# A change to a kernel

A Trainium2 kernel in Tile for eight cores. Each change is traced through the code before it is run; then its result is given, and at the end why.

## The inputs

From the reference program:

~~~python
D_MODEL = 1024
BATCH = 1
SEQ = 256
DEPTH = 1
DEC_BATCH = 1
DEC_SEQ = 1024
PAST_LEN = 128
N_ATTN_HEADS = 8
N_KV_HEADS = 2
ATTN_HEAD_DIM = 64
WINDOW = 128
ATTN_BLOCK = 128
ROPE_THETA = 10000.0
N_GLA_HEADS = 4
GLA_KEY_DIM = 64
GLA_VALUE_DIM = 128
GLA_GATE_RANK = 16
GLA_GATE_NORMALIZER = 16.0
GLA_CHUNK = 64
D_FF = 2816
EPS = 1e-6
ATTN_Q = N_ATTN_HEADS * ATTN_HEAD_DIM
ATTN_KV = N_KV_HEADS * ATTN_HEAD_DIM
GLA_QK = N_GLA_HEADS * GLA_KEY_DIM
GLA_V = N_GLA_HEADS * GLA_VALUE_DIM
MIX_WIDTH = ATTN_Q + GLA_V
IN_SPLIT_OFFSETS = [ATTN_Q, ATTN_Q + ATTN_KV, ATTN_Q + 2 * ATTN_KV, ATTN_Q + 2 * ATTN_KV + GLA_QK, ATTN_Q + 2 * ATTN_KV + 2 * GLA_QK, ATTN_Q + 2 * ATTN_KV + 2 * GLA_QK + GLA_V, ATTN_Q + 2 * ATTN_KV + 2 * GLA_QK + 2 * GLA_V, ATTN_Q + 2 * ATTN_KV + 2 * GLA_QK + 2 * GLA_V + GLA_GATE_RANK]
IN_PROJ_WIDTH = ATTN_Q + 2 * ATTN_KV + 2 * GLA_QK + 2 * GLA_V + 2 * GLA_GATE_RANK
kernel_name = 'hymba_swa_gla_macaron_encoder'
def setup_float32(seed: int = 0) -> dict:
    key = jax.random.key(0)
    ks = jax.random.split(key, 24)
    f32 = jnp.float32
    def w(k, shape, fan_in):
        return jax.random.normal(k, shape, f32) * (fan_in ** -0.5)
    def gain(k, shape):
        return 1.0 + 0.01 * jax.random.normal(k, shape, f32)
    return {
        'x_prompt': jax.random.normal(ks[0], (BATCH, SEQ, D_MODEL), f32),
        'x_sample': jax.random.normal(ks[1], (DEC_BATCH, DEC_SEQ, D_MODEL), f32),
        'norm_ffn1': gain(ks[2], (DEPTH, D_MODEL)),
        'w_ffn1_gate': w(ks[3], (DEPTH, D_MODEL, D_FF), D_MODEL),
        'w_ffn1_up': w(ks[4], (DEPTH, D_MODEL, D_FF), D_MODEL),
        'w_ffn1_down': w(ks[5], (DEPTH, D_FF, D_MODEL), D_FF),
        'norm_mix': gain(ks[6], (DEPTH, D_MODEL)),
        'w_in': w(ks[7], (DEPTH, D_MODEL, IN_PROJ_WIDTH), D_MODEL),
        'attn_sink': 0.5 * jax.random.normal(ks[8], (DEPTH, N_ATTN_HEADS), f32),
        'w_gla_decay_fwd': w(ks[9], (DEPTH, GLA_GATE_RANK, GLA_QK), GLA_GATE_RANK),
        'b_gla_decay_fwd': 0.1 * jax.random.normal(ks[10], (DEPTH, GLA_QK), f32),
        'w_gla_decay_bwd': w(ks[11], (DEPTH, GLA_GATE_RANK, GLA_QK), GLA_GATE_RANK),
        'b_gla_decay_bwd': 0.1 * jax.random.normal(ks[12], (DEPTH, GLA_QK), f32),
        'gla_out_norm': gain(ks[13], (DEPTH, GLA_VALUE_DIM)),
        'w_out': w(ks[14], (DEPTH, MIX_WIDTH, D_MODEL), MIX_WIDTH),
        'norm_ffn2': gain(ks[15], (DEPTH, D_MODEL)),
        'w_ffn2_gate': w(ks[16], (DEPTH, D_MODEL, D_FF), D_MODEL),
        'w_ffn2_up': w(ks[17], (DEPTH, D_MODEL, D_FF), D_MODEL),
        'w_ffn2_down': w(ks[18], (DEPTH, D_FF, D_MODEL), D_FF),
        'norm_final': gain(ks[19], (D_MODEL,)),
    }
def setup_float32(seed=0):
    import zlib
    import numpy as np
    out = dict(_drawn_inputs(seed))
    spreads = {}
    factors = {'norm_ffn1': 8.0,
     'norm_mix': 6.739,
     'attn_sink': 8.0,
     'b_gla_decay_fwd': 4.622,
     'b_gla_decay_bwd': 4.784,
     'gla_out_norm': 8.0,
     'norm_ffn2': 8.0,
     'norm_final': 5.676}
    for name, (base, spread) in spreads.items():
        noise = np.random.default_rng([zlib.crc32(name.encode()), seed]).standard_normal(out[name].shape)
        drawn = base * np.exp(spread * noise) if base else spread * noise
        out[name] = __import__('jax').numpy.asarray(drawn.astype(out[name].dtype))
    for name, factor in factors.items():
        out[name] = (out[name] * factor).astype(out[name].dtype)
    return out
def setup_inputs():
    return {k: jnp.asarray(v).astype(jnp.bfloat16) for k, v in setup_float32(0).items()}
~~~

## The kernel

This version passes the check below. Parts that the changes do not touch are left out, as marked.

~~~python
from contextlib import ExitStack
import numpy as np
import ml_dtypes
from concourse import bass, mybir
from concourse.libnrt import (
    PhysicalAddress,
    get_dma_mask_from_physical,
    logical_to_physical_core_id,
)
BF = mybir.dt.bfloat16
F32 = mybir.dt.float32
I32 = mybir.dt.int32
AF = mybir.ActivationFunctionType
OP = mybir.AluOpType
PE = mybir.EngineType.PE
ACT = mybir.EngineType.Activation
SP = mybir.EngineType.SP
POOL = mybir.EngineType.Pool
NT = 320
ARMS = 128
EPS = 1e-6
SUBS = ((128, 192), (0, 128))
BLK = ((0, 128), (128, 128), (256, 64))
# ... lines 24 to 95 left out
NWARM = 24
def kernel(tc, ins, outs):
    nc = tc.nc
    V, S, G, T, D = nc.vector, nc.scalar, nc.gpsimd, nc.tensor, nc.sync
# ... lines 100 to 102 left out
    def arm_peer(arm, lg):
        pp = logical_to_physical_core_id(lg, arm.node_id_4, trn_type="TRN2")
        pa = PhysicalAddress.from_phys(pp)
        mask = get_dma_mask_from_physical(arm.pa.phys, pp)
        return dict(pid=pa.pnc, routing_id=pa.rid, dma_engine_mask=mask)
    def incs(arm, src, dst):
        a = logical_to_physical_core_id(src, arm.node_id_4, trn_type="TRN2")
        b = logical_to_physical_core_id(dst, arm.node_id_4, trn_type="TRN2")
        return bin(get_dma_mask_from_physical(a, b)).count("1")
    with ExitStack() as es:
        sb = es.enter_context(tc.sbuf_pool(name="sb", bufs=1))
        wk = es.enter_context(tc.sbuf_pool(name="wk", bufs=2))
        pg = es.enter_context(tc.psum_pool(name="pg", bufs=2))
        pb = es.enter_context(tc.psum_pool(name="pb", bufs=4))
        def bank(name, dt=F32):
            return pb.tile([128, 512 if dt == F32 else 1024], dt, name=name, tag="b")
        def dbank(name):
            return pg.tile([128, 2, 512], F32, name=name, tag="gu")
# ... lines 121 to 123 left out
        def st(shape, dt, name, tag=None, til=None):
            a, b = ph[0], ph[0] if til is None else til
            size = int(np.prod(shape[1:])) * (4 if dt == F32 else 2)
            size = -(-size // 32) * 32
            if tag in tags:
                off = tags[tag]
            else:
                off = 0
                for o, e in sorted((o, e) for o, e, x, y in placed if x <= b and a <= y):
                    if off + size <= o:
                        break
                    off = max(off, e)
                if tag:
                    tags[tag] = off
            placed.append((off, off + size, a, b))
            return sb.tile(shape, dt, name=name, tag=name, offset=off)
        def wt(shape, dt, name, tag):
            return wk.tile(shape, dt, name=name, tag=tag)
        last_mm = [None]
        def keep(t, n):
            for i in range(n):
                T.matmul(t[:, 1, 320:512], lhsT=ones[:], rhs=xm[:, i % 8, 0:192], start=True, stop=True)
        def keep2(t, n):
            for i in range(n):
                T.matmul(t[:, 1, 384:512], lhsT=ones[:], rhs=ones[:], start=True, stop=True)
        def mm(out, lhsT, rhs, start, stop):
            last_mm[0] = T.matmul(out, lhsT=lhsT, rhs=rhs, start=start, stop=stop)
        def bc(ap, n):
            return ap.unsqueeze(1).to_broadcast([ap.shape[0], n, ap.shape[1]])
# ... lines 153 to 155 left out
        YP = ((0, 512), (512, 384), (896, 128))
        r3e = [st([128, w], BF, f"r3e_{i}", til=9) for i, (_, w) in enumerate(YP)]
        rk = st([128, 3, NT], BF, "rk", til=9)
        rdc = st([128, 3, 4], F32, "rdc", til=9)
# ... lines 160 to 169 left out
        def pair_sends(pairs):
            js = [(sems.pop(), dst, src) for dst, src in pairs]
            for arm in tc.SwitchCoreId([POOL], n=ARMS):
                peer = dict(
                    pid=arm.pa.pnc ^ 1,
                    routing_id=arm.pa.rid,
                    dma_engine_mask=get_dma_mask_from_physical(arm.pa.phys, arm.pa.phys ^ 1),
                )
                for sem, dst, src in js:
                    cc.remote_dma(dst, src, remote_sem=sem, **peer)
            return [lambda sem=sem, dst=dst: cc.wait_inc(sem, 16, acquire=[dst]) for sem, dst, src in js]
        def pair_send(dst, src):
            return pair_sends([(dst, src)])[0]
# ... lines 183 to 190 left out
        def rows8(nm):
            return ins[nm][:].flatten().rearrange("(a b) -> a b", b=128)
# ... lines 193 to 195 left out
        S.dma_start(out=idt[:], in_=tabs["cst"][:, 0:128])
        G.dma_start(out=grow1[:], in_=rows8("norm_ffn1"))
        D.dma_start(out=xp[:], in_=ins["x_prompt"][0, :, :])
        S.dma_start(out=xs[1][:], in_=ins["x_sample"][0, 128:256, :])
        S.preload_act_table_set("natural_log_exp_and_others")
        FC = ((0, 2), (2, 4), (4, 6), (6, 8), (8, 10), (10, 11))
        def make_gu(i, til):
            wg, wu, loads = [], [], []
            for c, (a, b) in enumerate(FC):
                for lst, nm in ((wg, "gate"), (wu, "up")):
                    lst.append(st([128, 8, (b - a) * 128], BF, f"w{i}{nm}{c}", tag=f"w{nm}{c}", til=til))
            for c, (a, b) in enumerate(FC):
                for lst, nm in ((wg, "gate"), (wu, "up")):
                    src = ins[f"w_ffn{i}_{nm}"][0].rearrange("(k p) f -> p k f", p=128)
# ... lines 210 to 212 left out
            def gate(k, f):
                c = [j for j, (a, b) in enumerate(FC) if a <= f < b][0]
                o = (f - FC[c][0]) * 128
                return wg[c][:, k, o : o + 128], wu[c][:, k, o : o + 128]
            return gate, loads
        def make_d(i, til):
            wd = [st([128, 1024], BF, f"w{i}d{k}", til=til) for k in range(11)]
            loads = [(wd[k][:], ins[f"w_ffn{i}_down"][0, k * 128 : k * 128 + 128, :]) for k in range(11)]
            return wd, loads
# ... lines 222 to 227 left out
        one = st([128, 1], F32, "one", til=9)
# ... lines 229 to 244 left out
        WK, WKS, WV, WGQ, WGK, WQ, WGG = 32, 160, 288, 608, 736, 864, 1120
        D.dma_start(out=win[:, :, 0:32], in_=w_in[:, :, 2304:2336])
        D.dma_start(out=win[:, :, 32:96], in_=w_in[:, :, bass.ds(par * 64 + 512, 64)])
        for i, nm in enumerate(("norm_mix", "norm_ffn2", "norm_final")):
            D.dma_start(out=grow[8 * i : 8 * i + 8, :], in_=rows8(nm))
        D.dma_start(out=grow[24:25, :], in_=ins["gla_out_norm"][:, :])
# ... lines 251 to 280 left out
        def pump(n):
            for o, i in late[:n]:
                d = D.dma_start(out=o, in_=i)
                tc.add_manual_dep(
                    d.ins,
                    last_mm[0].ins.name,
                    mybir.DependencyInfo(mybir.DependencyClass.Sync, mybir.DependencyReason.DATA),
                    reason="paced weight load",
                )
            del late[:n]
# ... lines 291 to 297 left out
        def warmup(n):
            for i in range(n):
                T.matmul(warm[:, i % 2, 0:128], lhsT=ones[:], rhs=ones[:], start=True, stop=True)
# ... lines 301 to 325 left out
        def rstat(ss, n, name, scale):
            ln = wt([128, NT], F32, "ln", "t1")
            S.activation(ln[:, 0:n], ss, AF.Ln, bias=eps[:], scale=scale)
            r = st([128, n], F32, name, til=ph[0] + (ph[0] == 3))
            S.activation(r[:], ln[:, 0:n], AF.Exp, scale=-0.5)
            return r
        ph[0] = 1
        h1 = st([128, 11, NT], BF, "h1", til=2)
        def gu1(gu, f, w):
            for k in range(8):
                mm(gu[:, w, 0:NT], gate1(k, f)[w], xg[:, k, :], k == 0, k == 7)
        def act1(gu, f):
            tmp = wt([128, 2, NT], BF, "gutmp", "t1")
            V.tensor_tensor(out=tmp[:], in0=gu[:, :, 0:NT], in1=bc(R1[:], 2), op=OP.mult)
            sl = wt([128, NT], BF, "slt", "t2")
            S.activation(sl[:], tmp[:, 0, :], AF.Silu)
            V.tensor_tensor(out=h1[:, f, :], in0=tmp[:, 1, :], in1=sl[:], op=OP.mult)
# ... lines 343 to 348 left out
        R1 = rstat(ss[:, 0:NT], NT, "R1", 1.0 / 1024)
        S.preload_act_table_set("silu_and_others")
        gu1(g01[0], 0, 1)
        act1(g01[0], 0)
        gu1(g01[1], 1, 1)
        act1(g01[1], 1)
        for f in range(2, 11):
# ... lines 356 to 358 left out
            act1(gu, f)
        S.preload_act_table_set("natural_log_exp_and_others")
        ph[0] = 2
        x1 = st([128, 8, NT], F32, "x1", til=9)
# ... lines 363 to 367 left out
        def down1(dn, m, ks):
            for k in ks:
                mm(dn[:, 0:NT], wd1[k][:, 128 * m : 128 * m + 128], h1[:, k, :], k == 0, k == 10)
                if m in (2, 4) and k == 4:
                    pump(2)
        def down1_out(dn, m):
            S.activation(s1[:, m, :], dn[:, 0:NT], AF.Copy, scale=0.5)
            V.scalar_tensor_tensor(
                out=x1[:, m, :], in0=dn[:, 0:NT], scalar=0.5, in1=xT[:, m, :], op0=OP.mult, op1=OP.add
            )
        def recv1(a, b):
            for m in range(a, b):
                V.tensor_tensor(out=x1[:, m, :], in0=x1[:, m, :], in1=r1[:, m, :], op=OP.add)
                if m not in XA:
                    V.tensor_scalar(out=xm[:, m, :], in0=x1[:, m, :], scalar1=gmix[:, m : m + 1], scalar2=None, op0=OP.mult)
        XA = ()
        def sq1(a, b):
            for m in range(a, b):
                if m in XA:
                    S.activation(xm[:, m, :], x1[:, m, :], AF.Copy, scale=gmix[:, m : m + 1])
                S.activation(xmq[:, m, :], x1[:, m, :], AF.Square)
        PIECES = ((0, 2), (2, 4), (4, 6), (6, 7), (7, 8))
# ... lines 390 to 396 left out
        gpb = bank("gpb")
        for pi, (a, b) in enumerate(PIECES[1:], 1):
            for m in range(a, b):
                dn = bank("dn")
# ... lines 401 to 423 left out
        ORD = ((2, 1, 0), (0, 1, 2))
        C = st([128, 4, 3], F32, "C")
# ... lines 426 to 437 left out
        R = rstat(ss[:, 0:NT], NT, "Rm", 1.0 / 1024)
# ... lines 439 to 445 left out
        def ring(dst, src, half=False):
            sem = sems.pop()
            for arm in tc.SwitchCoreId([POOL], n=ARMS):
                lg = arm.logical
                base, r = lg - lg % 8, lg % 8
                g, p = r // 2, r % 2
                for j in range(3):
                    to = (g + 3 - j) % 4
                    part = (src[:, 0:256] if to > g else src[:, 256:512]) if half else src[:]
                    cc.remote_dma(dst[:, j, :], part, remote_sem=sem, **arm_peer(arm, base + 2 * to + p))
                tot = sum(incs(arm, base + 2 * ((g + j) % 4) + p, lg) for j in (1, 2, 3))
                cc.wait_inc(sem, tot, acquire=[dst[:]])
        ring(rk, kr)
        pump(1)
        nm = st([128, 10], F32, "nm", til=5)
        den = st([128, 10], F32, "den", til=5)
# ... lines 462 to 464 left out
        def kpiece(b, j):
            i = b - 1 + j
            if i < 0:
                return rk[:, 2, 128:256], rv[2][:, 64:128]
            if i > 1:
                return rk[:, 0, 0:128], rv[0][:, 0:64]
            return kr[:, 128 * i : 128 * i + 128], va[:, i, :]
        JO = (0, 2, 1)
        def scores(b, hs):
            us_ = []
            for h in hs:
                e64 = slice(64 * (h % 2), 64 * (h % 2) + 64)
                sp = bank("sp")
                mm(sp[:, 0:256], ident, amask[:, 256 * b : 256 * b + 256], True, False)
                mm(sp[:, 384:385], ident, sinkb[:, h : h + 1], False, False)
                order = [1, 2, 0] if b == 0 else [0, 1, 2]
                for x, j in enumerate(order):
                    mm(
                        sp[:, 128 * JO[j] : 128 * JO[j] + 128], qr[e64, h // 2, 128 * b : 128 * b + 128], kpiece(b, j)[0][e64, :],
                        False, x == 2,
                    )
                us_.append((4 * b + h, sp))
            return us_
        def pscores():
            us_ = []
            for hp in range(2):
                sp = bank("sp")
                mm(sp[:, 64:256], ident, amask[:, 512:704], True, False)
                mm(sp[:, 256:257], ident, sinkb[:, 8 + hp : 9 + hp], False, False)
                for e in range(2):
                    e64 = slice(64 * e, 64 * e + 64)
                    for s in range(4):
                        rhs = kr[e64, 256:320] if s == 0 else rk[e64, s - 1, 256:320]
                        mm(sp[e64, 64 * s : 64 * s + 64], qr[e64, hp, 256:320], rhs, False, s == 3)
                us_.append((8 + hp, sp))
            return us_
        def smax(units, w):
            for u, sp in units:
                V.tensor_reduce(out=nm[:, u : u + 1], in_=sp[:, 0 : w + 1], axis=mybir.AxisListType.X, op=OP.max, negate=True)
        def sexp(units, w):
            ps = []
            for u, sp in units:
                p_ = st([128, 386], BF, f"p_{u}", tag=f"p_{u % 4}{u // 8}", til=5)
                S.activation(p_[:, 0 : w + 1], sp[:, 0 : w + 1], AF.Exp, bias=nm[:, u : u + 1], accum_out=den[:, u : u + 1])
                ps.append((u, p_))
            return ps
        def snorm(ps, eng=V):
            u0, u1 = ps[0][0], ps[-1][0] + 1
            V.reciprocal(rden[:, u0:u1], den[:, u0:u1])
            out = []
            for u, p_ in ps:
                rd = st([128, 128], BF, f"rd_{u}", tag=f"rd_{u % 4}{u // 8}", til=5)
                eng.tensor_scalar(out=rd[:], in0=ident, scalar1=rden[:, u : u + 1], scalar2=None, op0=OP.mult)
                out.append((p_, rd))
            return out
        def probs(b, hs, ps):
            pts = []
            for h, (p_, rd) in zip(hs, ps):
                tp = bank("ptp")
                for j in range(3):
                    mm(tp[:, 128 * j : 128 * j + 128], p_[:, 128 * JO[j] : 128 * JO[j] + 128], rd[:], True, True)
                pt = st([128, 384], BF, f"pt{b}{h}", tag=f"pt{h}", til=5)
                if b == 0 and h % 2:
                    S.copy(out=pt[:], in_=tp[:, 0:384])
                else:
                    V.tensor_copy(out=pt[:], in_=tp[:, 0:384])
                pts.append(pt)
            return pts
        def attend(b, pts, out):
            for h in range(4):
                e, hp = h % 2, h // 2
                for j in range(3):
                    mm(out[64 * e : 64 * e + 64, hp, :], kpiece(b, j)[1], pts[h][:, 128 * j : 128 * j + 128], j == 0, j == 2)
            (V.tensor_copy if b else S.copy)(out=oma[:, :, 128 * b : 128 * b + 128], in_=out)
# ... lines 539 to 552 left out
        def pattend(pts):
            for hp in range(2):
                for e in range(2):
                    for s in range(4):
                        vv = va[0:64, 2, :] if s == 0 else rv[s - 1][0:64, 128:192]
                        mm(
                            oT[64 * e : 64 * e + 64, hp, 256:320], vv, pts[hp][:, 128 * s + 64 * e : 128 * s + 64 * e + 64], s == 0, s == 3
                        )
            V.tensor_copy(out=oma[:, :, 256:320], in_=oT[:, :, 256:320])
        dq = dbank("dq")
        def qproj(j):
            for k in range(8):
                mm(dq[:, j, 0:NT], win[:, k, WQ + 128 * j : WQ + 128 * j + 128], xm[:, k, :], k == 0, k == 7)
        qproj(0)
        pump(1)
        sn = bank("sn")
        for i, (o, n) in enumerate(BLK):
            mm(sn[0:n, i : i + 1], R[0:1, o : o + n], one[0:1, 0:1], True, True)
        z01, z2 = bank("z01"), bank("z2")
        for i, (o, n) in enumerate(BLK):
            dst = z01[:, 256 * i : 256 * i + 256] if i < 2 else z2[0:64, 0:256]
            mm(dst, rT[:, o : o + n], wdec[:], True, True)
        qproj(1)
        pump(1)
        la = st([128, 3, 256], BF, "la")
        zz = ((z01, 0, 128, 512), (z2, 2, 64, 256))
# ... lines 579 to 597 left out
        for j, w in ((0, WGQ), (1, WGK)):
            for k in range(8):
                mm(dg[:, j, 0:NT], win[:, k, w : w + 128], xm[:, k, :], k == 0, k == 7)
            pump(1)
            if j == 0:
                qp = dbank("qp")
# ... lines 604 to 608 left out
        V.tensor_tensor(out=qr[:], in0=qc[:], in1=qs[:], op=OP.add)
        gqk = st([128, 2, NT], BF, "gqk")
        V.tensor_tensor(out=gqk[:], in0=dg[:, :, 0:NT], in1=bc(R[:], 2), op=OP.mult)
        def vblock(i):
            o, n = BLK[i]
            dvi = bank("dvi")
            for k in range(8):
                mm(dvi[0:n, 0:320], xm[:, k, o : o + n], win[:, k, WV : WV + 320], k == 0, k == 7)
            return dvi
        def vout(i, dvi):
            n = BLK[i][1]
            S.activation(gv[0:n, i, :], dvi[0:n, 64:320], AF.Copy, scale=rn[0:n, i : i + 1])
            V.tensor_scalar(out=va[0:n, i, :], in0=dvi[0:n, 0:64], scalar1=rn[0:n, i : i + 1], scalar2=None, op0=OP.mult)
        cb = dbank("cb")
        for i, (o, n) in enumerate(BLK):
            for d in range(2):
                tri = cst[:, 512 + 128 * d : 640 + 128 * d] if i < 2 else cst[0:64, 768 + 64 * d : 832 + 64 * d]
                ext = cst[:, 896:898] if i < 2 else cst[0:64, 898:900]
                lh = la[0:n, i, 128 * d : 128 * d + 128]
                mm(cb[:, d, o : o + n], lh, tri, True, True)
                mm(cb[:, d, 320 + 2 * i : 322 + 2 * i], lh, ext, True, True)
        sc = st([128, 2, 6], F32, "sc")
        S.activation(sc[:], cb[:, :, 320:326], AF.Exp)
        e2 = wt([128, 2, NT], BF, "e2", "t1")
        S.activation(e2[:], cb[:, :, 0:NT], AF.Exp, scale=-1.0)
        e1 = wt([128, 2, NT], BF, "e1", "t1")
        S.activation(e1[:], cb[:, :, 0:NT], AF.Exp, bias=ln8[:])
        dv0 = vblock(0)
        pump(1)
        vout(0, dv0)
        dt_ = st([128, 2, 3], F32, "dt")
        scv = sc[:].rearrange("p d (a b) -> p d a b", b=2)
        V.tensor_tensor(out=dt_[:], in0=scv[:, :, :, 0], in1=scv[:, :, :, 1], op=OP.mult)
        sdc = st([128, 4], F32, "sdc")
        gsd = sdc[:].rearrange("p (a b) -> p a b", b=2)
        V.tensor_tensor(out=gsd[:, :, 0:1], in0=dt_[:, :, 0:1], in1=dt_[:, :, 1:2], op=OP.mult)
        V.tensor_copy(out=gsd[:, :, 1:2], in_=dt_[:, :, 2:3])
        ring(rdc, sdc)
        ke = st([128, 2, NT], BF, "ke")
        V.tensor_tensor(out=ke[:], in0=bc(gqk[:, 1, :], 2), in1=e2[:], op=OP.mult)
        dsc = st([128, 8, 128], BF, "dsc")
        scf = st([128, 2], F32, "scf")
        for d in range(2):
            V.tensor_tensor(out=scf[:, d : d + 1], in0=sc[:, d, 2 * d + 1 - d : 2 * d + 2 - d], in1=dt_[:, d, 1 - d : 2 - d], op=OP.mult)
        for i in range(3):
            for d in range(2):
                (G if i == 1 else V).tensor_scalar(
                    out=dsc[:, 2 * i + d, :], in0=ident, scalar1=sc[:, d, 2 * i + 1 - d : 2 * i + 2 - d], scalar2=None, op0=OP.mult
                )
        for d in range(2):
            V.tensor_scalar(out=dsc[:, 6 + d, :], in0=ident, scalar1=scf[:, d : d + 1], scalar2=None, op0=OP.mult)
        qe = st([128, 2, NT], BF, "qe")
        V.tensor_tensor(out=qe[:], in0=bc(gqk[:, 0, :], 2), in1=e1[:], op=OP.mult)
        vout(1, vblock(1))
        pump(2)
        kn = st([128, 8, 128], BF, "kn")
        ktp = [bank("ktpa"), bank("ktpb")]
        for c in range(8):
            i2, d = (c // 2, c % 2) if c < 6 else (c - 6, c - 6)
            pos = (0, 1, 2, 3, 6, 7, 4, 5)[c]
            o2, n2 = BLK[i2]
            mm(ktp[pos // 4][0:n2, 128 * (pos % 4) : 128 * (pos % 4) + 128], ke[:, d, o2 : o2 + n2], dsc[:, c, :], True, True)
        S.copy(out=kn[:, 0:4, :].rearrange("p a b -> p (a b)"), in_=ktp[0][:])
        V.tensor_copy(out=kn[:, 4:6, :].rearrange("p a b -> p (a b)"), in_=ktp[1][:, 0:256])
        V.tensor_copy(out=kn[0:64, 6:8, :].rearrange("p a b -> p (a b)"), in_=ktp[1][0:64, 256:512])
        kd = st([128, 2], F32, "kd")
        V.tensor_tensor(out=kd[:, 0:1], in0=sc[:, 0, 2:3], in1=dt_[:, 0, 0:1], op=OP.mult)
        V.tensor_tensor(out=kd[:, 1:2], in0=sc[:, 1, 1:2], in1=dt_[:, 1, 1:2], op=OP.mult)
        vout(2, vblock(2))
        pump(1)
        sc1 = scores(1, (0, 1))
        smax(sc1, 384)
        gmask = bc(cst[:, 1024:1280], 2)
        am = [st([128, 4, 128], BF, f"am{h}") for h in range(2)]
        aps = dbank("ap")
        for h in range(2):
            for i in range(2):
                for d in range(2):
                    c = (2 * i + d) * 128
                    o = 128 * i
                    mm(
                        aps[:, h, c : c + 128], ke[64 * h : 64 * h + 64, d, o : o + 128], qe[64 * h : 64 * h + 64, d, o : o + 128], True, True
                    )
        us, up = bank("us"), bank("up")
        def ustate(dst, parts):
            for h in range(2):
                for x, (c, i) in enumerate(parts):
                    n = BLK[i][1]
                    mm(
                        dst[64 * h : 64 * h + 64, :], kn[0:n, c, 64 * h : 64 * h + 64],
                        gv[0:n, i, 128 * h : 128 * h + 128], x == 0, x == len(parts) - 1,
                    )
        ustate(us[:, 0:128], ((4, 0), (2, 1)))
        ustate(us[:, 256:384], ((5, 1), (1, 0)))
        ustate(us[:, 128:256], ((6, 2),))
        ustate(us[:, 384:512], ((7, 2),))
        ustate(up[:, 0:128], ((0, 0),))
        ustate(up[:, 128:256], ((3, 1),))
        S.copy(out=gs[:], in_=us[:])
        ring(gr, gs, half=True)
        ring(rvt, va[:].rearrange("p a b -> p (a b)"))
        for h in range(2):
            V.tensor_tensor(
                out=am[h][:].rearrange("p (a b) c -> p a (b c)", a=2),
                in0=aps[:, h, :].rearrange("p (a c) -> p a c", a=2), in1=gmask, op=OP.mult,
            )
        Us = st([128, 2, 128], F32, "Us")
        S.activation(Us[:, 0, :], up[:, 0:128], AF.Copy, scale=sc[:, 0, 2:3])
        S.activation(Us[:, 1, :], up[:, 128:256], AF.Copy, scale=sc[:, 1, 1:2])
        grv = rdc[:].rearrange("p j c -> p c j")
        for d in range(2):
            order = ORD[d]
            q2 = slice(2 * d, 2 * d + 2)
            V.tensor_scalar(
                out=C[:, q2, order[1]], in0=grv[:, q2, order[0]],
                scalar1=gm[:, 3 * d + order[1] : 3 * d + order[1] + 1], scalar2=None, op0=OP.mult,
            )
            V.scalar_tensor_tensor(
                out=C[:, q2, order[2]], in0=grv[:, q2, order[0]], scalar=gm[:, 3 * d + order[2] : 3 * d + order[2] + 1],
                in1=grv[:, q2, order[1]], op0=OP.mult, op1=OP.mult,
            )
        for c in range(4):
            for x, j in enumerate(ORD[c // 2][1:]):
                V.tensor_scalar(out=diag[:, c, j, :], in0=ident, scalar1=C[:, c, j : j + 1], scalar2=None, op0=OP.mult)
        e1a = sexp(sc1, 384)
        ps1 = snorm(e1a, G)
        dgg = dbank("dgg")
        def ggproj(j):
            for k in range(8):
                mm(dgg[:, j, 0:NT], win[:, k, WGG + 128 * j : WGG + 128 * j + 128], xm[:, k, :], k == 0, k == 7)
        ggproj(0)
        pump(2)
        ggproj(1)
        pump(2)
        sg = st([128, 2, NT], BF, "sg")
        gt = st([128, 2, NT], F32, "gt", tag="gt")
        gtb = st([128, 2, NT], BF, "gtb", tag="gtb")
        ggr = st([128, 2, NT], BF, "ggr")
        V.tensor_tensor(out=ggr[:], in0=dgg[:, :, 0:NT], in1=bc(R[:], 2), op=OP.mult)
        V.tensor_scalar(out=sg[:], in0=ggr[:], scalar1=-60.0, scalar2=None, op0=OP.max)
        S.activation(gt[:], sg[:], AF.Exp, scale=-1.0)
        sc1 = scores(1, (2, 3))
        smax(sc1, 384)
        og = dbank("og")
        sin = [bank("sina"), bank("sinb")]
        for c in range(4):
            for j in range(3):
                dst = sin[c % 2][:, 128 * (c // 2) : 128 * (c // 2) + 128]
                mm(dst, diag[:, c, j, :], gr[:, j, 128 * (c % 2) : 128 * (c % 2) + 128], j == 0, j == 2)
        SS = {}
        for d in range(2):
            for i in range(3):
                SS[d, i] = st([128, 128], BF, f"SS{d}{i}")
                src = sin[i == 2][:, 128 * d : 128 * d + 128]
                sc_ = sc[:, d, 2 * i + d : 2 * i + d + 1]
                if i == 1 - d:
                    V.scalar_tensor_tensor(out=SS[d, i][:], in0=src, scalar=kd[:, d : d + 1], in1=Us[:, d, :], op0=OP.mult, op1=OP.add)
                elif i == 2:
                    S.activation(SS[d, i][:], src, AF.Copy, scale=sc_)
                else:
                    V.tensor_scalar(out=SS[d, i][:], in0=src, scalar1=sc_, scalar2=None, op0=OP.mult)
        app = dgg[0:64, :, 320:448]
        for h in range(2):
            h64 = slice(64 * h, 64 * h + 64)
            for d in range(2):
                mm(app[:, h, 64 * d : 64 * d + 64], ke[h64, d, 256:320], qe[h64, d, 256:320], True, True)
        pump(1)
        for d in range(2):
            V.tensor_tensor(
                out=amp[0:64].rearrange("p (h d) c -> p h d c", d=2)[:, :, d, :],
                in0=app[:, :, 64 * d : 64 * d + 64],
                in1=bc(cst[0:64, 1024 + 128 * d : 1088 + 128 * d], 2),
                op=OP.mult,
            )
        e1b = sexp(sc1, 384)
        ps1 += snorm(e1b, G)
        S.activation(gt[:], gt[:], AF.Ln, bias=1.0)
        for h in range(2):
            for i, (o, n) in enumerate(BLK[:2]):
                for d in range(2):
                    mm(og[:, h, o : o + n], gv[:, i, 128 * h : 128 * h + 128], am[h][:, 2 * i + d, :], i + d == 0, False)
        for h in range(2):
            h64 = slice(64 * h, 64 * h + 64)
            for i, (o, n) in enumerate(BLK):
                for d in range(2):
                    mm(og[:, h, o : o + n], SS[d, i][h64, :], qe[h64, d, o : o + n], False, False)
        for h in range(2):
            for d in range(2):
                mm(og[:, h, 256:320], gv[:, 2, 128 * h : 128 * h + 128], amp[:, 2 * h + d, :], False, d == 1)
        pump(5)
        osq = st([128, 2, NT], BF, "osq")
        gt2 = st([128, 2, NT], BF, "gt2")
        S.activation(osq[:], og[:, :, 0:NT], AF.Square)
        S.activation(gtb[:], gt[:], AF.Exp, scale=-1.0)
        V.tensor_tensor(out=sg[:], in0=ggr[:], in1=gtb[:], op=OP.mult)
        V.scalar_tensor_tensor(out=gt2[:], in0=og[:, :, 0:NT], scalar=ggla, in1=sg[:], op0=OP.mult, op1=OP.mult)
        pt1 = probs(1, (0, 1), ps1[0:2])
        psc = pscores()
        pump(3)
        smax(psc, 256)
        pt1 += probs(1, (2, 3), ps1[2:4])
        epa = sexp(psc, 256)
        psp = snorm(epa)
        gln = st([128, 2, NT], BF, "gln", tag="gtb")
        glt = st([128, 2, NT], F32, "glt", tag="gt")
        gss = dbank("gss")
        for h in range(2):
            mm(gss[:, h, 0:NT], ones[:], osq[:, h, :], True, True)
        S.activation(glt[:], gss[:, :, 0:NT], AF.Ln, bias=eps[:], scale=1.0 / 128)
        S.activation(gln[:], glt[:], AF.Exp, scale=-0.5)
        V.tensor_tensor(out=omg[:], in0=gt2[:], in1=gln[:], op=OP.mult)
        oT = dbank("oT")
        attend(1, pt1, oT[:, :, 128:256])
        pump(3)
        ph[0] = 4
        wd2, ld2 = make_d(2, 9)
        late.extend(ld2)
        late.append((gfin[:], ins["norm_final"][:].partition_broadcast(128)))
        x2, xf, xfq = [], [], []
        for si, (o, n) in enumerate(SUBS):
            x2.append(x1[:, :, o : o + n])
            xf.append(st([128, 8, n], BF, f"xf_{si}", til=9))
            xfq.append(st([128, 8, n], BF, f"xfq_{si}", til=9))
        s2 = [st([128, 8, n], BF, f"s2_{i}") for i, (_, n) in enumerate(SUBS)]
        xb2 = st([128, 8, 128], BF, "xb2", til=9)
        omix = [oma[:, 0], oma[:, 1], omg[:, 0], omg[:, 1]]
        def oproj(si, items, kss=((2, 3), (0, 1))):
            o, n = SUBS[si]
            for ks in kss:
                for bank_ap, ms in items:
                    for x, m in enumerate(ms):
                        for k in ks:
                            mm(
                                bank_ap[:, x * n : x * n + n], wout[:, k, 128 * m : 128 * m + 128], omix[k][:, o : o + n],
                                x == 0 and k == 2, k == 1 and x == len(ms) - 1,
                            )
            return [(ms, b_[:, 0 : len(ms) * n].rearrange("p (m t) -> p m t", t=n)) for b_, ms in items]
        def oev(si, part):
            ms, ov = part
            sl_ = slice(ms[0], ms[-1] + 1)
            S.copy(out=s2[si][:, sl_, :], in_=ov)
        def oadd(si, part):
            ms, ov = part
            sl_ = slice(ms[0], ms[-1] + 1)
            V.tensor_tensor(out=x2[si][:, sl_, :], in0=ov, in1=x2[si][:, sl_, :], op=OP.add)
        def orecv(si, parts, r):
            base = parts[0][0][0]
            for ms, ov in parts:
                sl_ = slice(ms[0], ms[-1] + 1)
                V.tensor_tensor(out=x2[si][:, sl_, :], in0=x2[si][:, sl_, :], in1=r[:, ms[0] - base : ms[-1] + 1 - base, :], op=OP.add)
                for m in ms:
                    if m % 2 == 0:
                        V.tensor_scalar(out=xf[si][:, m, :], in0=x2[si][:, m, :], scalar1=gffn2[:, m : m + 1], scalar2=None, op0=OP.mult)
                    else:
                        S.activation(xf[si][:, m, :], x2[si][:, m, :], AF.Copy, scale=gffn2[:, m : m + 1])
        ppt = pprobs(psp)
        da = dbank("opa")
        ia = [(da[:, 0, :], (0, 1)), (da[:, 1, :], (2, 3))]
        oproj(0, ia, ((2, 3),))
        pattend(ppt)
        pa_ = oproj(0, ia, ((0, 1),))
        for p_ in pa_:
            oev(0, p_)
        wa = pair_send(r2[0][:], s2[0][:, 0:4, :])
        pb_ = oproj(0, [(bank("op_"), (4, 5)), (bank("op_"), (6, 7))])
        for p_ in pb_:
            oev(0, p_)
        wb = pair_send(r2[1][:], s2[0][:, 4:8, :])
        for p_ in pa_:
            oadd(0, p_)
        sc0 = scores(0, (0, 1))
        g0 = dbank("gu2")
        keep2(g0, 10)
        wa()
        orecv(0, pa_, r2[0])
        for p_ in pb_:
            oadd(0, p_)
        sc0 += scores(0, (2, 3))
        keep2(g0, 10)
        wb()
        orecv(0, pb_, r2[1])
        smax(sc0, 384)
        ph[0] = 5
        h2 = [st([128, 11, n], BF, f"h2_{si}") for si, (_, n) in enumerate(SUBS)]
        R2 = [None, None]
        def squares2(si):
            for m0 in range(0, 8, 4):
                S.activation(xfq[si][:, m0 : m0 + 4, :], x2[si][:, m0 : m0 + 4, :], AF.Square)
        def stat2(si):
            n = SUBS[si][1]
            ss = bank("ss3")
            for k in range(8):
                mm(ss[:, 0:n], ones[:], xfq[si][:, k, :], k == 0, k == 7)
            if si == 0:
                R2[si] = rstat(ss[:, 0:n], n, f"R2_{si}", 1.0 / 1024)
            else:
                nv_, na, r = (st([128, n], F32, f"q{c}") for c in range(3))
                ni = st([128, n], I32, "qi")
                V.tensor_scalar(out=nv_[:], in0=ss[:, 0:n], scalar1=1.0 / 1024, scalar2=EPS, op0=OP.mult, op1=OP.add)
                V.tensor_scalar(out=ni[:], in0=nv_[:].bitcast(I32), scalar1=1, scalar2=None, op0=OP.arith_shift_right)
                V.tensor_scalar(out=ni[:], in0=ni[:], scalar1=-1, scalar2=0x5F3759DF, op0=OP.mult, op1=OP.add)
                cur = ni[:].bitcast(F32)
                for it in range(3):
                    V.tensor_tensor(out=na[:], in0=cur, in1=cur, op=OP.mult)
                    V.scalar_tensor_tensor(out=na[:], in0=nv_[:], scalar=-0.5, in1=na[:], op0=OP.mult, op1=OP.mult)
                    V.scalar_tensor_tensor(out=r[:], in0=na[:], scalar=1.5, in1=cur, op0=OP.add, op1=OP.mult)
                    cur = r[:]
                R2[si] = r
        def gu2(si, f0, nf):
            n = SUBS[si][1]
            gu = dbank("gu2")
            for w in range(2):
                for f in range(f0, f0 + nf):
                    for k in range(8):
                        mm(gu[:, w, (f - f0) * n : (f - f0) * n + n], gate2(k, f)[w], xf[si][:, k, :], k == 0, k == 7)
            return gu
        def gu2_halves(gu, si, f0, nf):
            n = SUBS[si][1]
            for k0 in (0, 4):
                for w in range(2):
                    for f in range(f0, f0 + nf):
                        for k in range(k0, k0 + 4):
                            mm(
                                gu[:, w, (f - f0) * n : (f - f0) * n + n], gate2(k, f)[w], xf[si][:, k, :],
                                k == 0 and f == f0, k == 7 and f == f0 + nf - 1,
                            )
        def act2(si, f0, nf, gu):
            n = SUBS[si][1]
            tmp = wt([128, 2, 512], BF, "gutmp2", "t1")
            V.tensor_tensor(
                out=tmp[:, :, 0 : nf * n].rearrange("p w (f t) -> p w f t", t=n),
                in0=gu[:, :, 0 : nf * n].rearrange("p w (f t) -> p w f t", t=n),
                in1=R2[si][:].unsqueeze(1).unsqueeze(1).to_broadcast([128, 2, nf, n]),
                op=OP.mult,
            )
            sl = wt([128, 512], BF, "slt2", "t2")
            S.activation(sl[:, 0 : nf * n], tmp[:, 0, 0 : nf * n], AF.Silu)
            V.tensor_tensor(
                out=h2[si][:, f0 : f0 + nf, :].rearrange("p f t -> p (f t)"), in0=tmp[:, 1, 0 : nf * n], in1=sl[:, 0 : nf * n], op=OP.mult
            )
        tiles0 = [(f, min(2, 11 - f)) for f in range(0, 11, 2)]
        gu2_halves(g0, 0, *tiles0[0])
        pump(len(late) - 12)
        e0a = sexp(sc0[0:2], 384)
        squares2(0)
        stat2(0)
        e0a += sexp(sc0[2:4], 384)
        ps0 = snorm(e0a)
        g1 = gu2(0, *tiles0[1])
        pump(4)
        pt0 = probs(0, (0, 1, 2, 3), ps0)
        attend(0, pt0, bank("oT0")[:, 0:256].rearrange("p (a t) -> p a t", a=2))
        pc_ = oproj(1, [(bank("op_"), (0, 1, 2, 3)), (bank("op_"), (4, 5, 6, 7))])
        for p_ in pc_:
            oev(1, p_)
        wc = pair_send(r2[2][:], s2[1][:])
        for p_ in pc_:
            oadd(1, p_)
        S.preload_act_table_set("silu_and_others")
        act2(0, *tiles0[0], g0)
        act2(0, *tiles0[1], g1)
        act2(0, *tiles0[2], gu2(0, *tiles0[2]))
        pump(2)
        wc()
        orecv(1, pc_, r2[2])
        squares2(1)
        V.tensor_copy(out=xb2[:], in_=x2[1])
        act2(0, *tiles0[3], gu2(0, *tiles0[3]))
        pump(2)
        act2(0, *tiles0[4], gu2(0, *tiles0[4]))
        pump(2)
        stat2(1)
        act2(0, *tiles0[5], gu2(0, *tiles0[5]))
        pump(2)
        act2(1, 0, 2, gu2(1, 0, 2))
        s3 = [st([128, 8, 192], BF, "s3_0"), st([128, 1024], BF, "s3_1")]
        y0 = st([128, 8, 192], BF, "y0")
        y0q = st([128, 8, 192], BF, "y0q")
        def yrecv(m0):
            waits[5 + m0 // 4]()
            V.tensor_tensor(out=y0[:, m0 : m0 + 4, :], in0=x2[0][:, m0 : m0 + 4, :], in1=r3[m0 // 4][:], op=OP.add)
            S.activation(y0q[:, m0 : m0 + 4, :], y0[:, m0 : m0 + 4, :], AF.Square)
        for m0 in range(0, 8, 4):
            for ma in (m0, m0 + 2):
                dn = bank("dn2")
                dnv = dn[:, 0:384].rearrange("p (m t) -> p m t", t=192)
                for m in (ma, ma + 1):
                    for k in range(11):
                        mm(dnv[:, m - ma, :], wd2[k][:, 128 * m : 128 * m + 128], h2[0][:, k, :], k == 0, k == 10)
                S.activation(s3[0][:, ma : ma + 2, :], dnv, AF.Copy, scale=0.5)
                V.scalar_tensor_tensor(
                    out=x2[0][:, ma : ma + 2, :], in0=dnv, scalar=0.5, in1=x2[0][:, ma : ma + 2, :], op0=OP.mult, op1=OP.add
                )
                if ma == 4:
                    yrecv(0)
            waits.append(pair_send(r3[m0 // 4][:], s3[0][:, m0 : m0 + 4, :]))
        g1 = gu2(1, 2, 3)
        yrecv(4)
        ssn = st([128, 8], F32, "ssn")
        V.memset(ssn[:], 1.0)
        rr = st([128, 4], F32, "rr")
        sqj = st([128, 512], BF, "sqj")
        ssy = bank("ssy")
        yts = []
        OB = ((1, 0, 128), (2, 128, 64))
        for i, o, n in OB:
            yt = bank("yt", BF)
            for m in range(8):
                T.transpose(yt[0:n, 128 * m : 128 * m + 128], y0[:, m, o : o + n], ident)
            yts.append(yt)
            if i == 1:
                for i_, o_, n_ in OB:
                    for m in range(8):
                        mm(ssy[0:n_, i_ : i_ + 1], y0q[:, m, o_ : o_ + n_], ones[:, 0:1], m == 0, m == 7)
        col = {}
        for i, o, n in OB:
            col[i] = [st([128, 1], F32, f"n{c}{i}") for c in range(3)], st([128, 1], I32, f"ni{i}")
        for i, o, n in OB:
            (nv_, nh, na), ni = col[i]
            V.tensor_scalar(out=nv_[0:n], in0=ssy[0:n, i : i + 1], scalar1=1.0 / 1024, scalar2=EPS, op0=OP.mult, op1=OP.add)
            V.tensor_scalar(out=ni[0:n], in0=nv_[0:n].bitcast(I32), scalar1=1, scalar2=None, op0=OP.arith_shift_right)
            V.tensor_scalar(out=ni[0:n], in0=ni[0:n], scalar1=-1, scalar2=0x5F3759DF, op0=OP.mult, op1=OP.add)
            V.tensor_scalar(out=nh[0:n], in0=nv_[0:n], scalar1=-0.5, scalar2=None, op0=OP.mult)
        for it in range(3):
            for i, o, n in OB:
                (nv_, nh, na), ni = col[i]
                cur = rr[0:n, i : i + 1] if it else ni[0:n].bitcast(F32)
                V.scalar_tensor_tensor(out=na[0:n], in0=nh[0:n], scalar=cur, in1=cur, op0=OP.mult, op1=OP.mult)
                V.scalar_tensor_tensor(out=rr[0:n, i : i + 1], in0=na[0:n], scalar=1.5, in1=cur, op0=OP.add, op1=OP.mult)
        def gather(parts, late_=False):
            js = [(sems.pop(), *p) for p in parts]
            for arm in tc.SwitchCoreId([POOL, SP], n=ARMS):
                lg = arm.logical
                base, r = lg - lg % 8, lg % 8
                g, p = r // 2, r % 2
                for sem, buf, yo, n, sl, dsts in js:
                    hn = n // 2
                    o = p * hn + (64 * (g // 2) if n == 64 else 0)
                    slot = g % 2 if n == 64 else g
                    cc.remote_dma(buf[o : o + hn, slot, :], yo[p * hn : p * hn + hn, sl], remote_sem=sem, **arm_peer(arm, base))
                if r == 0:
                    for sem, buf, yo, n, sl, dsts in js:
                        cc.wait_inc(sem, sum(incs(arm, base + c, base) for c in range(8)), acquire=[buf[:]])
                        for dst, src in dsts:
                            D.dma_start(out=dst, in_=src)
        osm = outs[1][0].rearrange("(g t) d -> t g d", g=4)
        full = slice(0, 1024)
        for (i, o, n), yt in zip(OB, yts):
            yo = st([128, 1024], BF, f"yo{i}")
            V.scalar_tensor_tensor(out=yo[0:n, :], in0=yt[0:n, :], scalar=rr[0:n, i : i + 1], in1=gfin[0:n, :], op0=OP.mult, op1=OP.mult)
            if i == 1:
                gather([(fb[1], yo, n, full, [(osm[128:256, :, :], fb[1][:])])])
            else:
                gather([(fb[2], yo, n, full, [
                    (
                        outs[0][0, 128 * gh : 128 * gh + 128, :].rearrange("(g t) d -> t g d", g=2),
                        fb[2][64 * gh : 64 * gh + 64, :, :],
                    )
                    for gh in range(2)
                ])])
        act2(1, 2, 3, g1)
        act2(1, 5, 4, gu2(1, 5, 4))
        act2(1, 9, 2, gu2(1, 9, 2))
        S.preload_act_table_set("natural_log_exp_and_others")
        y1 = st([128, 1024], BF, "y1")
        yg = st([128, 1024], BF, "yg")
        yo0 = st([128, 1024], BF, "yo0")
        yes = []
        for i, (c0, w) in enumerate(YP):
            ye = bank("ye")
            yes.append(ye)
            for k in range(11):
                mm(ye[:, 0:w], h2[1][:, k, :], wd2[k][:, c0 : c0 + w], k == 0, k == 10)
                if k == 0:
                    for m in range(w // 128):
                        mm(ye[:, 128 * m : 128 * m + 128], xb2[:, c0 // 128 + m, :], ident, False, False)
            S.activation(s3[1][:, c0 : c0 + w], ye[:, 0:w], AF.Copy, scale=0.5)
        waits += pair_sends([(r3e[i][:], s3[1][:, c0 : c0 + w]) for i, (c0, w) in enumerate(YP)])
        bsum = st([128, 1], F32, "bsum")
        for i, (c0, w) in enumerate(YP):
            waits[7 + i]()
            cs = slice(c0, c0 + w)
            V.scalar_tensor_tensor(out=y1[:, cs], in0=yes[i][:, 0:w], scalar=0.5, in1=r3e[i][:], op0=OP.mult, op1=OP.add)
            S.activation(sqj[:, 0:w], y1[:, cs], AF.Square, accum_out=ssn[:, i : i + 1])
            if i == 1:
                V.tensor_tensor(out=bsum[:], in0=ssn[:, 0:1], in1=ssn[:, 1:2], op=OP.add)
                V.tensor_scalar(out=bsum[:], in0=bsum[:], scalar1=1.0 / 1024, scalar2=EPS, op0=OP.mult, op1=OP.add)
            V.tensor_tensor(out=yg[:, cs], in0=y1[:, cs], in1=gfin[:, cs], op=OP.mult)
        S.activation(rr[:, 0:1], ssn[:, 2:3], AF.Ln, bias=bsum[:], scale=1.0 / 1024)
        S.activation(rr[:, 0:1], rr[:, 0:1], AF.Exp, scale=-0.5)
        V.tensor_scalar(out=yo0[:, 0:512], in0=yg[:, 0:512], scalar1=rr[:, 0:1], scalar2=None, op0=OP.mult)
        S.activation(yo0[:, 512:1024], yg[:, 512:1024], AF.Copy, scale=rr[:, 0:1])
        hs = [slice(0, 512), slice(512, 1024)]
        gather([(fb0[h], yo0, 128, hs[h], [(osm[0:128, :, hs[h]], fb0[h][:])]) for h in range(2)])
~~~

## The check

Each version is built for the chip and then run in the instruction-level simulator with its race detector on. The run must end, and the outputs must be finite and agree with the reference within bounds. A version can fail by a data race, a semaphore race, a deadlock, NaN or inf, wrong values, a read of memory that it has not written, or a refusal by the build. The simulator fills memory that was never written with NaN and refuses most reads of bytes that still belong to an earlier tile. Tile gives a tile its slot at its first write; tiles of one tag take their slots in the order in which the code first writes them, while other ready work may be reordered; a deadlock over slots is found when the kernel is built.

## Change 1, to the kernel above

~~~diff
--- before.py
+++ after.py
@@ -806,9 +806,9 @@
         psc = pscores()
         pump(3)
         smax(psc, 256)
-        pt1 += probs(1, (2, 3), ps1[2:4])
         epa = sexp(psc, 256)
         psp = snorm(epa)
+        pt1 += probs(1, (2, 3), ps1[2:4])
         gln = st([128, 2, NT], BF, "gln", tag="gtb")
         glt = st([128, 2, NT], F32, "glt", tag="gt")
         gss = dbank("gss")
@@ -817,6 +817,7 @@
         S.activation(glt[:], gss[:, :, 0:NT], AF.Ln, bias=eps[:], scale=1.0 / 128)
         S.activation(gln[:], glt[:], AF.Exp, scale=-0.5)
         V.tensor_tensor(out=omg[:], in0=gt2[:], in1=gln[:], op=OP.mult)
+        sc0 = scores(0, (0, 1))
         oT = dbank("oT")
         attend(1, pt1, oT[:, :, 128:256])
         pump(3)
@@ -829,7 +830,7 @@
             x2.append(x1[:, :, o : o + n])
             xf.append(st([128, 8, n], BF, f"xf_{si}", til=9))
             xfq.append(st([128, 8, n], BF, f"xfq_{si}", til=9))
-        s2 = [st([128, 8, n], BF, f"s2_{i}") for i, (_, n) in enumerate(SUBS)]
+        s2 = [st([128, 8, n], BF, f"s2_{i}", til=5) for i, (_, n) in enumerate(SUBS)]
         xb2 = st([128, 8, 128], BF, "xb2", til=9)
         omix = [oma[:, 0], oma[:, 1], omg[:, 0], omg[:, 1]]
         def oproj(si, items, kss=((2, 3), (0, 1))):
@@ -866,6 +867,8 @@
         ia = [(da[:, 0, :], (0, 1)), (da[:, 1, :], (2, 3))]
         oproj(0, ia, ((2, 3),))
         pattend(ppt)
+        smax(sc0, 384)
+        e0a = sexp(sc0, 384)
         pa_ = oproj(0, ia, ((0, 1),))
         for p_ in pa_:
             oev(0, p_)
@@ -876,15 +879,13 @@
         wb = pair_send(r2[1][:], s2[0][:, 4:8, :])
         for p_ in pa_:
             oadd(0, p_)
-        sc0 = scores(0, (0, 1))
+        sc0 = scores(0, (2, 3))
         g0 = dbank("gu2")
-        keep2(g0, 10)
+        keep2(g0, 12)
         wa()
         orecv(0, pa_, r2[0])
         for p_ in pb_:
             oadd(0, p_)
-        sc0 += scores(0, (2, 3))
-        keep2(g0, 10)
         wb()
         orecv(0, pb_, r2[1])
         smax(sc0, 384)
@@ -949,14 +950,17 @@
         tiles0 = [(f, min(2, 11 - f)) for f in range(0, 11, 2)]
         gu2_halves(g0, 0, *tiles0[0])
         pump(len(late) - 12)
-        e0a = sexp(sc0[0:2], 384)
+        e0a += sexp(sc0, 384)
         squares2(0)
         stat2(0)
-        e0a += sexp(sc0[2:4], 384)
         ps0 = snorm(e0a)
         g1 = gu2(0, *tiles0[1])
         pump(4)
         pt0 = probs(0, (0, 1, 2, 3), ps0)
+        S.preload_act_table_set("silu_and_others")
+        act2(0, *tiles0[0], g0)
+        g2 = gu2(0, *tiles0[2])
+        pump(2)
         attend(0, pt0, bank("oT0")[:, 0:256].rearrange("p (a t) -> p a t", a=2))
         pc_ = oproj(1, [(bank("op_"), (0, 1, 2, 3)), (bank("op_"), (4, 5, 6, 7))])
         for p_ in pc_:
@@ -964,21 +968,19 @@
         wc = pair_send(r2[2][:], s2[1][:])
         for p_ in pc_:
             oadd(1, p_)
-        S.preload_act_table_set("silu_and_others")
-        act2(0, *tiles0[0], g0)
         act2(0, *tiles0[1], g1)
-        act2(0, *tiles0[2], gu2(0, *tiles0[2]))
+        act2(0, *tiles0[2], g2)
+        act2(0, *tiles0[3], gu2(0, *tiles0[3]))
         pump(2)
         wc()
         orecv(1, pc_, r2[2])
         squares2(1)
         V.tensor_copy(out=xb2[:], in_=x2[1])
-        act2(0, *tiles0[3], gu2(0, *tiles0[3]))
-        pump(2)
         act2(0, *tiles0[4], gu2(0, *tiles0[4]))
         pump(2)
+        g5 = gu2(0, *tiles0[5])
         stat2(1)
-        act2(0, *tiles0[5], gu2(0, *tiles0[5]))
+        act2(0, *tiles0[5], g5)
         pump(2)
         act2(1, 0, 2, gu2(1, 0, 2))
         s3 = [st([128, 8, 192], BF, "s3_0"), st([128, 1024], BF, "s3_1")]
~~~

### Trace

1. Hunks in diff order.
 - Hunk 1: `pt1 += probs(1, (2, 3), ps1[2:4])` moves behind `sexp(psc)` and `snorm(epa)`. Touches PSUM tag "b" and SBUF tags `pt2`, `pt3`.
 - Hunk 2: `sc0 = scores(0, (0, 1))` is issued before `oT` and `attend(1)`: two "b" banks, live earlier.
 - Hunk 3: `s2` gets `til=5`: 8·192·2 = 3072 and 8·128·2 = 2048 bytes per partition.
 - Hunk 4: `smax` and `sexp` of heads 0 and 1 sit after `pattend`: `nm`, `den`, `p_0`, `p_1`.
 - Hunk 5: `sc0` is rebound to heads 2 and 3; `keep2` runs once with 12.
 - Hunk 6: `e0a += sexp(sc0, 384)` moves before `squares2`; the silu preload, `act2` on `g0`, `g2` and a `pump(2)` move ahead of `attend(0)`.
 - Hunk 7: later `act2` calls and pumps are reordered; `g5` is computed before `stat2(1)`.

2. Hunk 1. Does each reader still follow its writer? `probs(1, (2, 3))` reads `ps1[2:4]`, filled by `ps1 += snorm(e1b, G)` well above. `attend(1, pt1, ...)` reads `pt1` after the moved line. `epa` uses units 8 and 9, tags `p_01` and `p_11`, and `rd_01` and `rd_11`, disjoint from the u 6 and 7 tags `p_20` and `p_30`. `den` columns are 8 and 9. No bytes are shared.

3. Tag "b" (4 slots) in first-write order: ptp×2, psc×2, ptp×2, sc0a×2, the banks of `pprobs`, op_×2, sc0b×2, ss3, ptp×4, oT0, op_×2, ss3.
 - Third pair: needs two slots. The first ptp pair is released by the `pt` copies, which depend on nothing later.
 - sc0a: needs the psc slots, released by `epa = sexp(psc, 256)`, which now stands before it.
 - `pprobs`: sc0a holds two slots, since its readers `smax(sc0)` and `sexp(sc0)` come after `pattend`. The two slots of ptp h2 and h3 are freed by their copies before that. The body of `pprobs` is left out. Its input has two units and `pattend` reads 512 columns of each, which is one fp32 bank per unit; two slots suffice for that. A body that kept more than two banks live could not proceed, but no printed line shows one.
 - op_×2: after `pprobs` copies out and sc0a is exponentiated, slots are free.
 - sc0b×2: op_×2 is still live until `oadd(0, p_)` over `pb_`, so 2 + 2 = 4 exactly.
 - ss3: op_ is released by that `oadd`, which needs the pool `wa` path but no later "b" bank. sc0b is released by `e0a += sexp(sc0, 384)`, ahead of `stat2(0)`.
 - The four ptp banks in `probs(0, ...)` are copied one at a time; oT0, op_×2 and the last ss3 follow with earlier releases.
 No cycle is formed by the printed lines.

4. Tag "gu" (2 slots of two banks): gss, oT, opa, g0, g1, g2, tiles 3, tiles 4, g5, gu2(1, 0).
 - g0 is first written by `keep2(g0, 12)` and takes oT's slot after `V.tensor_copy(out=oma[:, :, 256:320], ...)`, issued in `pattend`.
 - g1 needs opa: `for p_ in pa_: oadd(0, p_)` precedes it.
 - g2 needs g0 read: would `g2 = gu2(...)` be asked before that? No, `act2(0, *tiles0[0], g0)` stands directly above it.
 - Tiles 3 needs g1, freed by `act2(0, *tiles0[1], g1)`. Tiles 4 needs g2, freed by `act2(0, *tiles0[2], g2)`.
 - g5 takes the tiles 3 slot, already consumed; `stat2(1)` between g5 and its `act2` uses tag "b" only. gu2(1, 0) takes the slot of tiles 4.
 Every wait points backward.

5. PSUM flags in g0. `keep2` writes `t[:, 1, 384:512]` with start=True; `gu2_halves` writes columns 0:384 with first_mm only at k == 0 and f == f0. Could a keep2 matmul clear the bits mid-accumulation? All 12 come before `gu2_halves` in the code and need only `ones` and the slot, whereas `gu2_halves` needs `xf` behind `wa()`. The Trainium skill's PSUM page says a first_mm clears bits of the whole bank in its quadrants, and matmuls land in issue order, so the 12 finish first. Dropping the second `keep2` adds no risk.

6. Heads 0 and 1 early. `scores(0, (0, 1))` reads `qr`, `kr`, `rk`, `amask`, `sinkb`; for b = 0, `kpiece` gives `rk[:, 2, 128:256]`, `kr[:, 0:128]`, `kr[:, 128:256]`. `rk` was received by `ring(rk, kr)` and `qr` written long before; block 1 already used `qr` and `kr`. Columns 0:385 are fully written: mask 0:256, j = 1 in 256:384, sink in 384.
 `p_0` and `p_1` get tags `p_00` and `p_10`, the offsets of `p_4` and `p_5`. The last read of those is `probs(1, (0, 1), ...)`, earlier in the code, so the overlay waits on that release and nothing reads them afterwards. Phase 4 with til=5 covers the read in `probs(0, ...)`.

7. List contents. `e0a` = units 0, 1, then 2, 3. `sc0` is rebound after the first `sexp`, and the remaining `smax(sc0, 384)` fills `nm` 2 and 3 only. `snorm(e0a)` gives u0 = 0, u1 = 4; `den[:, 0:4]` is complete by then. `zip(hs, ps)` in `probs` pairs correctly.

8. SBUF overlays. Old `s2` lived in phase 4 only, so phase 5 tiles such as `h2` could overlay it. Now `act2(0, *tiles0[0], g0)` writes `h2[0]` before `oev(1, ...)` writes `s2[1]`. Would that overlay make `s2[1]` collide? With `til=5` its range (4, 5) meets that of `h2`, and first fit separates them, which closes it.
 Other data read after the now earlier `h2` write: `pt` (til=5), `r2`, `wout`, `oma`, `omg`, `va`, `rv`. The definitions of all but `pt` are left out, so an overlay by `h2` cannot be excluded from print. `x2` lies in `x1` (til=9), and `xf`, `xfq`, `xb2` have til=9. Growth is at most 5120 bytes in phase 5; the total cannot be formed.

9. Weight pumps. `late` ends with 11 `wd2` loads plus `gfin` = 12. `pump(len(late) - 12)` still comes before g1, so every gate and up load has been issued before the early g2. Then 4, 2, 2, 2, 2 = 12: the trips leave 8, 6, 4, 2, 0. `wd2` is first read in the down loop, after the last pump. No read before load.

10. Activation functions and statistics. The silu preload follows `stat2(0)` (Ln, Exp) and all `sexp` calls. Afterwards ACT runs Silu, Copy and Square until the later natural_log preload; `stat2(1)` takes the VectorE integer branch. `R2[0]` is set before the first `act2`, and `R2[1]` before `act2(1, 0, 2, ...)`, since `stat2(1)` still precedes it.

11. Semaphores. `pair_send` order remains wa, wb, wc, so `sems.pop()` pairs alike on all cores; `wc()` moves later but still precedes `orecv(1, pc_, r2[2])`. Each wait keeps its own semaphore and count of 16. Could `s2[1]` be rewritten while in flight? Nothing writes it again.

12. Weighing. The riskiest new access is the early `h2[0]` write against `s2[1]`, closed by `til=5`. What remains is the unseen lifetimes of `r2`, `wout`, `oma`, `omg`, `va` and `rv`, the bank count of `pprobs`, and 5 KiB of space. No printed line leads to a failure, so the forecast is that the version passes.

Verdict before the run: it passes the check (chance of passing: 82 in 100).

### Result

The version passed the check.

## Why change 1 passed

A near version deadlocked:

~~~text
concourse.bass_interp.DeadlockException: Deadlock detected!
Tile s2_1_3972 (needed by I-4568, InstTensorCopy from kernel.py::850) is waiting for a slot of tag 's2_1' (without tag= or offset=, a tile's tag is its name) of pool 'sb' (bufs=1); live tiles on the bytes of that tag's free slots: h2_0_4353.
Tile gutmp2_4744 (needed by I-4745, InstTensorTensor from kernel.py::939) is waiting for a slot of tag 't1' of pool 'wk' (bufs=2); all of that tag's slots are held by gutmp2_4701, gutmp2_4706.
Tile gu2_4805 (needed by I-4806, InstMatmult from kernel.py::150) is waiting for a slot of tag 'gu' of pool 'pg' (bufs=2); all of that tag's slots are held by gu2_4711, gu2_4765.
[cut]
~~~

From that version to this one:

~~~diff
--- before.py
+++ after.py
@@ -831,5 +831,5 @@
             xf.append(st([128, 8, n], BF, f"xf_{si}", til=9))
             xfq.append(st([128, 8, n], BF, f"xfq_{si}", til=9))
-        s2 = [st([128, 8, n], BF, f"s2_{i}") for i, (_, n) in enumerate(SUBS)]
+        s2 = [st([128, 8, n], BF, f"s2_{i}", til=5) for i, (_, n) in enumerate(SUBS)]
         xb2 = st([128, 8, 128], BF, "xb2", til=9)
         omix = [oma[:, 0], oma[:, 1], omg[:, 0], omg[:, 1]]
~~~

The riskiest place is the start of phase 5. The change puts `act2(0, *tiles0[0], g0)`, the first write of `h2[0]`, ahead of the `oev(1, p_)` loop, which makes the first write of `s2[1]`.

In `st`, a tile without `til` lives only in its own phase, and a later tile avoids only ranges with `x <= b and a <= y`. `s2` without `til` is (4, 4) and `h2` is (5, 5), so `h2[0]` may take the bytes of `s2[1]`. That was harmless in the earlier kernel, where `oev(1, p_)` and `wc = pair_send(r2[2][:], s2[1][:])` stood before the first `act2`.

With `til=5`, `s2` is (4, 5); it is placed before `h2`, and first fit separates them.

The near version's message shows the other case: `s2_1_3972`, needed by I-4568, waits for bytes held by `h2_0_4353`. `h2[0]` is read until the down loop, later in the code. Likely the `S.copy` in `oev` then held ScalarE before the Silu steps that feed `h2[0]`, so `gutmp2` and `gu` backed up as consequences. That a slot is taken at first write is stated in the check above; that it is freed only after the last access is how Tile releases a tile. The code allows the two tiles to share bytes, and the message shows that in the near version they did. The chip was not run.

The trace in hindsight. The forecast was right. Step 8 decided it: it asked whether `s2[1]` collides with the earlier `h2[0]` write and closed that with `til=5`, the one line by which the near version differs. It did not say that the collision would be a build deadlock. One clause is false: step 3 says that `oadd(0, p_)` over `pb_` needs the pool `wa` path. By default `cc.wait_inc` executes nothing and holds no engine; later accesses of `r2[0]` wait for the count, and that `oadd` does not touch `r2[0]`. At most it queues on VectorE behind the `orecv` that does, and the bank count of step 3 is unchanged. The recount holds: 3072 + 2048 = 5120 bytes, pumps 4 + 2 + 2 + 2 + 2 = 12, and the "gu" slot order. Steps 3, 8 and 9 rested partly on left-out lines: the body of `pprobs`, the lifetimes of `r2`, `wout`, `oma`, `omg`, `va` and `rv`, and the early contents of `late`. The pass settles the bank count, the space and those lifetimes for the simulator.

To carry over. When a tile's first write moves ahead of the first write of a tile from an earlier phase, check in the placement code whether the two lifetimes are declared to overlap; otherwise they may share bytes and the later first write can wait for ever.
